# A change to a kernel

A Trainium2 kernel in Tile. Each change is traced through the code before it is run; then its result is given, and at the end why.

## The inputs

From the reference program:

~~~python
D_MODEL = 1024
BATCH = 1
SEQ = 512
DEPTH = 1
ROPE_THETA = 500000.0
NORM_EPS = 1e-6
MLA_HEADS = 8
MLA_NOPE = 64
MLA_ROPE = 32
MLA_V = 64
KV_LORA = 4 * MLA_V
Q_LORA = 3 * KV_LORA
ATTN_Q_BLOCK = 128
MOBA_HEADS = 8
MOBA_HD = 64
MOBA_ROT = MOBA_HD // 4
MOBA_BLOCK = 256
MOBA_TOPK = 3
MOBA_Q_CHUNK = 32
N_GROUPS = 4
EXPERTS_PER_GROUP = 8
N_EXPERTS = N_GROUPS * EXPERTS_PER_GROUP
EXPERT_TOPK = 2
EXPERT_FF = 256
EXPERT_BLOCK = 256
IN_SPLITS = (Q_LORA, KV_LORA, MLA_ROPE,
             MOBA_HEADS * MOBA_HD, MOBA_HEADS * MOBA_HD, MOBA_HEADS * MOBA_HD,
             D_MODEL, D_MODEL)
IN_WIDTH = sum(IN_SPLITS)
kernel_name = 'hybrid_mla_moba_hmoe_block'
_drawn_inputs = setup_inputs
def setup_inputs(seed: int = 0) -> dict:
    key = jax.random.key(seed)
    ks = jax.random.split(key, 20)
    f32 = jnp.float32
    L = DEPTH
    def dense(k, shape, fan_in):
        return jax.random.normal(k, shape, f32) * fan_in ** -0.5
    def gain(k, shape):
        return 1.0 + 0.02 * jax.random.normal(k, shape, f32)
    return {
        'x': jax.random.normal(ks[0], (BATCH, SEQ, D_MODEL), f32),
        'attn_norm': gain(ks[1], (L, D_MODEL)),
        'w_in': dense(ks[2], (L, D_MODEL, IN_WIDTH), D_MODEL),
        'q_norm': gain(ks[3], (L, Q_LORA)),
        'w_uq': dense(ks[4], (L, Q_LORA, MLA_HEADS * (MLA_NOPE + MLA_ROPE)), Q_LORA),
        'kv_norm': gain(ks[5], (L, KV_LORA)),
        'w_ukv': dense(ks[6], (L, KV_LORA, MLA_HEADS * (MLA_NOPE + MLA_V)), KV_LORA),
        'w_o_mla': dense(ks[7], (L, MLA_HEADS * MLA_V, D_MODEL), MLA_HEADS * MLA_V),
        'w_o_moba': dense(ks[8], (L, MOBA_HEADS * MOBA_HD, D_MODEL), MOBA_HEADS * MOBA_HD),
        'w_out': dense(ks[9], (L, D_MODEL, D_MODEL), D_MODEL),
        'ffn_norm': gain(ks[10], (L, D_MODEL)),
        'w_router_group': dense(ks[11], (L, D_MODEL, N_GROUPS), D_MODEL),
        'b_router_group': 0.01 * jax.random.normal(ks[12], (L, N_GROUPS), f32),
        'w_router_expert': dense(ks[13], (L, N_GROUPS, D_MODEL, EXPERTS_PER_GROUP), D_MODEL),
        'b_router_expert': 0.01 * jax.random.normal(ks[14], (L, N_GROUPS, EXPERTS_PER_GROUP), f32),
        'w_exp_gate': dense(ks[15], (L, N_EXPERTS, D_MODEL, EXPERT_FF), D_MODEL),
        'w_exp_up': dense(ks[16], (L, N_EXPERTS, D_MODEL, EXPERT_FF), D_MODEL),
        'w_exp_down': dense(ks[17], (L, N_EXPERTS, EXPERT_FF, D_MODEL), EXPERT_FF),
        'final_norm': gain(ks[18], (D_MODEL,)),
    }
def setup_inputs(seed=0):
    import zlib
    import numpy as np
    out = dict(_drawn_inputs(seed))
    spreads = {}
    factors = {'attn_norm': 4.088,
     'q_norm': 5.575,
     'kv_norm': 8.0,
     'b_router_group': 27.408,
     'b_router_expert': 29.28,
     'final_norm': 8.433,
     'ffn_norm': 8.0}
    for name, (base, spread) in spreads.items():
        noise = np.random.default_rng([zlib.crc32(name.encode()), seed]).standard_normal(out[name].shape)
        drawn = base * np.exp(spread * noise) if base else spread * noise
        out[name] = jnp.asarray(drawn.astype(out[name].dtype))
    for name, factor in factors.items():
        out[name] = (out[name] * factor).astype(out[name].dtype)
    return out
~~~

## The kernel

This version passes the check below. Parts that the changes do not touch are left out, as marked.

~~~python
import math
from contextlib import ExitStack
import numpy as np
import concourse.bass as bass
import concourse.tile as tile
from concourse import mybir
from concourse.masks import make_identity
F32 = mybir.dt.float32
F32R = mybir.dt.float32r
BF16 = mybir.dt.bfloat16
F16 = mybir.dt.float16
I32 = mybir.dt.int32
U32 = mybir.dt.uint32
AF = mybir.ActivationFunctionType
ALU = mybir.AluOpType
AX = mybir.AxisListType
PSUM = bass.MemoryType.PSUM
P = 128
T = 512
NT = T // P
D = 1024
KD = D // P
QL, KVL, KR = 768, 256, 32
CC = QL + KVL + KR
H = 8
EPS = 1e-6
NEG = -1e30
NE = 32
NH = 18
class Layer:
    def __init__(self, ctx, tc, io):
        self.ctx, self.tc, self.nc, self.io = ctx, tc, tc.nc, io
    def evac_split(self, hi, lo, ps):
        nc = self.nc
        nc.scalar.copy(hi, ps)
        nc.vector.tensor_tensor(lo, ps, hi.bitcast(F32), ALU.subtract)
    def rstd(self, ss, n):
        nc = self.nc
        r = self.small.tile([P, 1], F32, name="rstd", tag="rstd", bufs=4)
        nc.gpsimd.tensor_scalar(r, ss, 1.0 / n, EPS, ALU.mult, ALU.add)
        nc.gpsimd.tensor_tensor(r, r, self.mhalf, ALU.pow)
        return r
    def load_split(self, src, shape, gain=None):
        nc = self.nc
        n = int(np.prod(shape))
        raw = self.wp.tile([P, n], F32, name="wraw", tag="wraw")
        hi = self.wp.tile([P, n], F32R, name="whi", tag="whi")
        lo = self.wp.tile([P, n], F32R, name="wlo", tag="wlo")
        rv, hv, lv = (w.rearrange("p (a b) -> p a b", a=shape[0]) for w in (raw, hi, lo))
        nc.sync.dma_start(rv, src)
        if gain is None:
            nc.scalar.copy(hi, raw)
            nc.vector.tensor_tensor(lo, raw, hi.bitcast(F32), ALU.subtract)
        else:
            for k in range(shape[0]):
                g = gain[:, k:k + 1]
                nc.scalar.mul(hv[:, k], rv[:, k], g)
                nc.vector.scalar_tensor_tensor(lv[:, k], rv[:, k], g, hv[:, k].bitcast(F32), ALU.mult, ALU.subtract)
        return hv, lv
    def half(self, name, dt=F32, shape=(2048,)):
        return self.big.tile([P] + list(shape), dt, name=name, tag="big")
    def ktiles(self, name, dt=F32, n=2):
        hs = [self.half(name, dt, (4, T)) for _ in range(n)]
        return hs
    def proj(self, w, groups, act_hi, act_lo, ncols, evac, gain):
        nc = self.nc
        ps = [self.acc.tile([P, 512], F32, name="pacc", tag="acc") for _ in range(NT)]
        ktot = sum(groups)
        k0 = 0
        for nk in groups:
            if self.first_w:
                hi, lo = self.first_w.pop(0)
            else:
                hi, lo = self.load_split(w(k0, nk), (nk, ncols), gain[:, k0:k0 + nk])
            for t in range(NT):
                ts = slice(t * P, (t + 1) * P)
                for k in range(nk):
                    kk = k0 + k
                    nc.tensor.matmul(ps[t][:, :ncols], act_hi[kk // 4][:, kk % 4, ts], hi[:, k], start=kk == 0, stop=False)
                    nc.tensor.matmul(ps[t][:, :ncols], act_hi[kk // 4][:, kk % 4, ts], lo[:, k], start=False, stop=False)
                    nc.tensor.matmul(ps[t][:, :ncols], act_lo[kk // 4][:, kk % 4, ts], hi[:, k], start=False, stop=kk == ktot - 1)
                if kk == ktot - 1:
                    evac(t, ps[t])
            k0 += nk
    def rope(self, dst, src, cc, ss, nh, half, f):
        nc = self.nc
        r = 2 * half
        t1 = self.rw.tile([P, nh, r], F32, name="rope1", tag="rope1", bufs=1)
        t2 = self.rw.tile([P, nh, r], F32, name="rope2", tag="rope2", bufs=1)
        def mul(o, a, b):
            nc.vector.scalar_tensor_tensor(o, a, f, b.unsqueeze(1).to_broadcast([P, nh, b.shape[1]]),
                                           ALU.mult, ALU.mult)
        mul(t1, src, cc)
        mul(t2[:, :, 0:half], src[:, :, half:r], ss[:, 0:half])
        mul(t2[:, :, half:r], src[:, :, 0:half], ss[:, half:r])
        nc.vector.tensor_tensor(dst, t1, t2, ALU.add)
    def setup(self):
        nc, tc, ctx, io = self.nc, self.tc, self.ctx, self.io
        self.const = ctx.enter_context(tc.tile_pool(name="const", bufs=1, side="left"))
        self.small = ctx.enter_context(tc.tile_pool(name="small", bufs=1, side="left"))
        self.big = ctx.enter_context(tc.tile_pool(name="big", bufs=16, side="left"))
        c = self.const
        self.ident = c.tile([P, P], F32, name="ident")
        make_identity(nc, self.ident)
        self.mhalf = c.tile([P, 1], F32, name="mhalf")
        nc.gpsimd.memset(self.mhalf, -0.5)
    def load_consts(self):
        nc, io, c = self.nc, self.io, self.rw
        self.mask = c.tile([P, T], BF16, name="mask", bufs=1)
        nc.gpsimd.dma_start(self.mask, io["mask"])
        self.rt = c.tile([P, NT, 96], F32, name="ropet", bufs=1)
        nc.sync.dma_start(self.rt, io["rope"].rearrange("(t p) c -> p t c", p=P))
        self.ccA = [self.rt[:, t, 0:32] for t in range(NT)]
        self.ssA = [self.rt[:, t, 32:64] for t in range(NT)]
        self.ccB = [self.rt[:, t, 64:80] for t in range(NT)]
        self.ssB = [self.rt[:, t, 80:96] for t in range(NT)]
    def normed_T(self):
        nc, io = self.nc, self.io
        self.hT = (self.ktiles("hThi", F32R), self.ktiles("hTlo", F32R))
        xs = [self.half("xs", F32, (2, D)) for _ in range(2)]
        junk = self.half("junk", F32, (2, D))
        self.ms = self.half("ms")
        g = self.ms[:, 0:2 * KD].rearrange("p (a j) -> p a j", a=2)
        nc.scalar.dma_start(g[:, 0], io["attn_norm"][0].rearrange("(j p) -> p j", p=P))
        nc.scalar.dma_start(g[:, 1, 0:6], io["q_norm"][0].rearrange("(j p) -> p j", p=P))
        nc.scalar.dma_start(g[:, 1, 6:8], io["kv_norm"][0].rearrange("(j p) -> p j", p=P))
        warm = self.mp.tile([P, 512], F32, name="ptr", tag="m")
        for i in range(10):
            nc.tensor.transpose(warm[:, 0:P], self.ident, self.ident)
        self.first_w = []
        with self.tc.manual_schedule(engines={mybir.EngineType.SP}):
            for t in range(NT):
                nc.sync.dma_start(xs[t // 2][:, t % 2], io["x"][0, t * P:(t + 1) * P, :])
                if t < 2:
                    self.first_w.append(self.load_split(self.w_in_view(0, CC // 3)(2 * t, 2), (2, CC // 3),
                                                        g[:, 0, 2 * t:2 * t + 2]))
            self.first_w.append(self.load_split(self.w_in_view(0, CC // 3)(4, 4), (4, CC // 3), g[:, 0, 4:8]))
        self.gx, self.gc = g[:, 0], g[:, 1]
        self.r = self.ms[:, 64:64 + 3 * NT].rearrange("p (a t) -> p a t", a=3)
        for t in range(NT):
            xt = xs[t // 2][:, t % 2]
            self.transpose_split(xt, KD, self.hT, 0, t)
            self.norm_factor(self.r[:, 0, t:t + 1], xt, junk[:, t % 2], D)
    def norm_factor(self, r, x, junk, n):
        nc = self.nc
        nc.scalar.activation(junk, x, AF.Square, accum_out=r)
        nc.gpsimd.tensor_scalar(r, r, 1.0 / n, EPS, ALU.mult, ALU.add)
        nc.gpsimd.tensor_tensor(r, r, self.mhalf, ALU.pow)
    def transpose_split(self, src, nblk, dst, k0, t):
        nc = self.nc
        g = 0
        while g < nblk:
            n = min(4 - (k0 + g) % 4, nblk - g)
            ps = self.mp.tile([P, 512], F32, name="ptr", tag="m")
            for j in range(n):
                nc.tensor.transpose(ps[:, j * P:(j + 1) * P], src[:, (g + j) * P:(g + j + 1) * P], self.ident)
            i, o = divmod(k0 + g, 4)
            hi, lo = (d[i][:, o:o + n, t * P:(t + 1) * P] for d in dst)
            self.evac_split(hi, lo, ps[:, :n * P].rearrange("p (a b) -> p a b", b=P))
            g += n
    def w_in_view(self, c0, nc_):
        w = self.io["w_in"][0]
        def v(k0, nk):
            return w[k0 * P:(k0 + nk) * P, c0:c0 + nc_].rearrange("(j p) f -> p j f", p=P)
        return v
    def mla_compress(self):
        nc = self.nc
        craw = [self.half("craw", F32, (2, D)) for _ in range(2)]
        self.kr = self.ms[:, 128:256].rearrange("p (t c) -> p t c", t=NT)
        W = CC // 3
        for ch in range(3):
            c0 = ch * W
            def evac(t, ps, c0=c0):
                n = min(W, D - c0)
                r = self.r[:, 0, t:t + 1]
                nc.scalar.mul(craw[t // 2][:, t % 2, c0:c0 + n], ps[:, :n], r)
                if n < W:
                    self.rope(self.kr[:, t].unsqueeze(1), ps[:, n:W].unsqueeze(1), self.ccA[t], self.ssA[t], 1, 16, r)
            self.proj(self.w_in_view(c0, W), (4, 4) if ch else (2, 2, 4), *self.hT, W, evac, self.gx)
        self.cT = (self.ktiles("cThi", F32R), self.ktiles("cTlo", F32R))
        junk = self.half("junk2", F32, (2, D))
        for t in range(NT):
            cr = craw[t // 2][:, t % 2]
            self.transpose_split(cr[:, QL:], KVL // P, self.cT, QL // P, t)
            self.transpose_split(cr[:, 0:QL], QL // P, self.cT, 0, t)
            self.norm_factor(self.r[:, 2, t:t + 1], cr[:, QL:D], junk[:, t % 2, QL:D], KVL)
            self.norm_factor(self.r[:, 1, t:t + 1], cr[:, 0:QL], junk[:, t % 2, 0:QL], QL)
        self.Rb = self.ms[:, 512:512 + T]
        ps = self.mp.tile([P, 512], F32, name="ptr", tag="m")
        for t in range(NT):
            nc.tensor.matmul(ps[:, t * P:(t + 1) * P], self.r[:, 0, t:t + 1].to_broadcast([P, P]), self.ident,
                             start=True, stop=True)
        nc.vector.tensor_copy(self.Rb, ps)
    def mla_qkv(self):
        nc, io = self.nc, self.io
        self.V = [self.half("Va", F32, (NT, 512)), None]
        self.kT = self.ktiles("kT")
        self.qT = self.ktiles("qT")
        wkv = io["w_ukv"][0]
        for ch in range(2):
            def evac(t, ps, ch=ch):
                pv = ps.rearrange("p (h c) -> p h c", c=128)
                kc = self.rw.tile([P, 4, 96], F32, name="kc", tag="rw")
                r = self.r[:, 2, t:t + 1]
                nc.vector.tensor_scalar(self.V[0][:, t, ch * 256:(ch + 1) * 256].rearrange("p (h c) -> p h c", c=64),
                                        pv[:, :, 64:128], r, None, ALU.mult)
                nc.scalar.mul(kc[:, :, 0:64], pv[:, :, 0:64], r)
                nc.gpsimd.tensor_copy(kc[:, :, 64:96], self.kr[:, t].unsqueeze(1).to_broadcast([P, 4, 32]))
                self.head_T(kc, self.kT[ch], t)
# ... lines 210 to 212 left out
        for ch in range(2):
            def evac(t, ps, ch=ch):
                pv = ps[:, :384].rearrange("p (h c) -> p h c", c=96)
                qr = self.rw.tile([P, 4, 96], F32, name="qr", tag="rw")
                r = self.r[:, 1, t:t + 1]
                nc.scalar.mul(qr[:, :, 0:64], pv[:, :, 0:64], r)
                self.rope(qr[:, :, 64:96], pv[:, :, 64:96], self.ccA[t], self.ssA[t], 4, 16, r)
                self.head_T(qr, self.qT[ch], t)
            self.proj(lambda k0, nk, ch=ch: wq[k0 * P:(k0 + nk) * P, ch * 384:(ch + 1) * 384]
                      .rearrange("(j p) f -> p j f", p=P), (3, 3), *self.cT, 384, evac, self.gc)
    def head_T(self, src, dst, t):
        nc = self.nc
        ps = self.mp.tile([P, 512], F32, name="ptr", tag="m")
        for h in range(4):
            nc.tensor.transpose(ps[0:96, h * P:(h + 1) * P], src[:, h], self.ident)
        nc.vector.tensor_copy(dst[0:96, :, t * P:(t + 1) * P],
                              ps[0:96].rearrange("p (a b) -> p a b", b=P))
    def moba_qkv(self):
# ... lines 231 to 233 left out
        for which in range(2):
            def evac(t, ps, which=which):
                pv = ps.rearrange("p (h c) -> p h c", c=64)
                qr = self.rw.tile([P, 8, 64], F32, name="qrb", tag="rw")
                r = self.r[:, 0, t:t + 1]
                nc.scalar.mul(qr[:, :, 16:64], pv[:, :, 16:64], r)
                self.rope(qr[:, :, 0:16], pv[:, :, 0:16], self.ccB[t], self.ssB[t], 8, 8, r)
                qf = qr.rearrange("p h c -> p (h c)")
                pt = self.mp.tile([P, 512], F32, name="ptr", tag="m")
                for m in range(4):
                    nc.tensor.transpose(pt[:, m * P:(m + 1) * P], qf[:, m * P:(m + 1) * P], self.ident)
                nc.vector.tensor_copy(self.QB[which][:, :, t * P:(t + 1) * P],
                                      pt.rearrange("p (a b) -> p a b", b=P))
            self.proj(self.w_in_view(CC + which * 512, 512), (4, 4), *self.hT, 512, evac, self.gx)
        def evac_v(t, ps):
            nc.scalar.mul(self.V[1][:, t, :], ps, self.r[:, 0, t:t + 1])
        self.proj(self.w_in_view(CC + 1024, 512), (4, 4), *self.hT, 512, evac_v, self.gx)
    def attention(self, br, pairs):
        nc = self.nc
        self.oT[br] = (self.half("oThi", F32R, (4, T)), self.half("oTlo", F32R, (4, T)))
        scale = (96 if br == 0 else 64) ** -0.5
        for m in pairs:
            O = self.op.tile([P, T], F32, name="O", tag="o")
            for i in range(NT):
                n = (i + 1) * P
                qs = slice(i * P, n)
                S = [self.mp.tile([P, 512], F32, name="S", tag="m") for _ in range(2)]
# ... lines 261 to 269 left out
                PT = []
                for h in range(2):
                    E = self.rw.tile([P, T], F32, name="E", tag="E", bufs=4)
                    mx = self.small.tile([P, 1], F32, name="mx", tag="mx", bufs=8)
                    sm = self.small.tile([P, 1], F32, name="sm", tag="sm", bufs=8)
# ... lines 275 to 278 left out
                    nc.vector.reciprocal(sm, sm)
                    nc.vector.tensor_scalar(E[:, :n], E[:, :n], sm, None, ALU.mult)
                    pt = self.mp.tile([P, 512], F32, name="ptr", tag="m")
                    for k in range(i + 1):
                        nc.tensor.transpose(pt[:, k * P:(k + 1) * P], E[:, k * P:(k + 1) * P], self.ident)
                    ptb = self.rw.tile([P, T], F32, name="PT", tag="PT", bufs=3)
                    if h == 0:
                        nc.scalar.copy(ptb[:, :n], pt[:, :n])
                    else:
                        nc.vector.tensor_copy(ptb[:, :n], pt[:, :n])
                    PT.append(ptb)
                for k in range(i + 1):
                    for h in range(2):
# ... lines 292 to 295 left out
    def gate_T(self, c0):
        nc = self.nc
        G = self.ktiles("gate")
        for ch in range(4):
            hi, lo = self.load_split(self.w_in_view(c0 + ch * 256, 256)(0, KD), (KD, 256), self.gx)
            for dd in range(2):
                d = ch * 2 + dd
                ds = slice(dd * P, (dd + 1) * P)
                ps = self.acc.tile([P, 512], F32, name="pacc", tag="acc")
                for k in range(KD):
                    nc.tensor.matmul(ps, hi[:, k, ds], self.hT[0][k // 4][:, k % 4], start=k == 0, stop=False)
                    nc.tensor.matmul(ps, hi[:, k, ds], self.hT[1][k // 4][:, k % 4], start=False, stop=False)
                    nc.tensor.matmul(ps, lo[:, k, ds], self.hT[0][k // 4][:, k % 4], start=False, stop=k == KD - 1)
                nc.vector.tensor_tensor(G[d // 4][:, d % 4], ps, self.Rb, ALU.mult)
        return G
    def mix(self, Ga, Gb):
        nc, io = self.nc, self.io
        HT = T // 2
        self.mT = [[self.half(n, F32R, (KD, HT)) for _ in range(2)] for n in ("mThi", "mTlo")]
        for ch in range(4):
            cs = slice(ch * 256, (ch + 1) * 256)
            Wa = self.load_split(io["w_o_mla"][0][:, cs].rearrange("(j p) f -> p j f", p=P), (4, 256))
            Wb = self.load_split(io["w_o_moba"][0][:, cs].rearrange("(j p) f -> p j f", p=P), (4, 256))
            for dd in range(2):
                d = ch * 2 + dd
                ds = slice(dd * P, (dd + 1) * P)
                gs = []
                for G, W, br in ((Ga, Wa, 0), (Gb, Wb, 1)):
                    g = G[d // 4][:, d % 4]
                    gs.append(g)
                    nc.scalar.activation(g, g, AF.Sigmoid)
                    ps = self.acc.tile([P, 512], F32, name="pacc", tag="acc")
                    for k in range(4):
                        nc.tensor.matmul(ps, W[0][:, k, ds], self.oT[br][0][:, k], start=k == 0, stop=False)
                        nc.tensor.matmul(ps, W[0][:, k, ds], self.oT[br][1][:, k], start=False, stop=False)
                        nc.tensor.matmul(ps, W[1][:, k, ds], self.oT[br][0][:, k], start=False, stop=k == 3)
                    nc.vector.tensor_tensor(g, g, ps, ALU.mult)
                nc.vector.tensor_tensor(gs[0], gs[0], gs[1], ALU.add)
                for h in range(2):
                    m, hi, lo = gs[0][:, h * HT:(h + 1) * HT], self.mT[0][h][:, d], self.mT[1][h][:, d]
                    nc.scalar.copy(hi, m)
                    nc.vector.tensor_tensor(lo, m, hi.bitcast(F32), ALU.subtract)
    def attn_out(self):
        nc, io = self.nc, self.io
        x2 = [self.half("x2", F32, (2, D)) for _ in range(2)]
        self.x2 = [x2[t // 2][:, t % 2] for t in range(NT)]
        for t in range(NT):
            nc.sync.dma_start(self.x2[t], io["x"][0, t * P:(t + 1) * P, :])
        w = io["w_out"][0].rearrange("(j p) f -> p j f", p=P)
        def mm(ps, t, k, hi, lo):
            ah, al = (self.mT[i][t // 2][:, k, (t % 2) * P:(t % 2 + 1) * P] for i in range(2))
            nc.tensor.matmul(ps, ah, hi, start=k == 0, stop=False)
            nc.tensor.matmul(ps, ah, lo, start=False, stop=False)
            nc.tensor.matmul(ps, al, hi, start=False, stop=k == KD - 1)
        def add(t, ps, cs):
            nc.vector.tensor_tensor(self.x2[t][:, cs], self.x2[t][:, cs], ps, ALU.add)
        ps = [self.acc.tile([P, 512], F32, name="pacc", tag="acc") for _ in range(NT)]
        for g in range(2):
            hi, lo = self.load_split(w[:, 4 * g:4 * g + 4, 0:512], (4, 512))
            for t in range(NT):
                for k in range(4):
                    mm(ps[t], t, 4 * g + k, hi[:, k], lo[:, k])
                if g == 1:
                    add(t, ps[t], slice(0, 512))
        self.hf = [self.bl.tile([P, D], F32, name="hf", tag="t4") for _ in range(3)]
        self.x2T = self.bl.tile([P, D], F32, name="x2T", tag="xg", bufs=2).rearrange("p (h c) -> p h c", h=2)
        ws = [self.load_split(w[:, :, c:c + 256], (KD, 256)) for c in (512, 768)]
        self.junk = self.bl.tile([P, D], F32, name="junk", tag="xg", bufs=2)
        units = [(p, t) for p in range(2) for t in range(NT)]
        self.lg = self.op.tile([P, T], F32, name="O", tag="o")[:, 0:160].rearrange("p (t c) -> p t c", c=40)
        E = mybir.EngineType
        with self.tc.manual_schedule(engines={E.PE, E.DVE, E.Activation}):
            R = {}
            for u in range(len(units) + 2):
                here = u < len(units)
                cur = R.get(u - 1)
                old = R.pop(u - 2, None)
                if here:
                    p, t = units[u]
                    hi, lo = ws[p]
                    ps = self.acc.tile([P, 512], F32, name="pacc", tag="acc")[:, 0:256]
                    for k in range(0, 3):
                        mm(ps, t, k, hi[:, k], lo[:, k])
                if cur:
                    cur.squares()
                    cur.transposes()
                if here:
                    for k in range(3, 6):
                        mm(ps, t, k, hi[:, k], lo[:, k])
                if cur:
                    cur.products()
# ... lines 387 to 390 left out
                if here:
                    for k in range(6, KD):
                        mm(ps, t, k, hi[:, k], lo[:, k])
                    add(t, ps, slice(512 + 256 * p, 768 + 256 * p))
                    R[u] = Route(self, p, t)
# ... lines 396 to 401 left out
    def route_setup(self):
        nc, tc, io, c = self.nc, self.tc, self.io, self.const
        self.dram = dp = self.ctx.enter_context(tc.tile_pool(name="dram", bufs=1, space=bass.MemoryType.DRAM))
        self.hfd = dp.tile([T, D], F32, name="hfd")
        self.Wd = dp.tile([T, NE], F32, name="Wd")
        self.wr = c.tile([P, KD, 40], F32, name="wr")
        nc.gpsimd.memset(self.wr, 0.0)
        nc.sync.dma_start(self.wr[:, :, 0:4], io["w_router_group"][0].rearrange("(j p) g -> p j g", p=P))
        for g in range(4):
            nc.sync.dma_start(self.wr[:, :, 8 + 8 * g:16 + 8 * g],
                              io["w_router_expert"][0, g].rearrange("(j p) e -> p j e", p=P))
        self.gpj = c.tile([P, KD], F32, name="gpj")
        nc.sync.dma_start(self.gpj, io["ffn_norm"][0].rearrange("(p j) -> p j", p=P))
        gcol = c.tile([P, KD], F32, name="gcol")
        nc.sync.dma_start(gcol, io["ffn_norm"][0].rearrange("(j p) -> p j", p=P))
        nc.vector.tensor_scalar(self.gpj, self.gpj, 32.0, None, ALU.mult)
        nc.vector.tensor_scalar(gcol, gcol, 32.0, None, ALU.mult)
        nc.vector.tensor_tensor(self.wr, self.wr, gcol.unsqueeze(2).to_broadcast([P, KD, 40]), ALU.mult)
        self.rb = c.tile([P, 40], F32, name="rb")
        nc.gpsimd.memset(self.rb, -3e38)
        nc.sync.dma_start(self.rb[:, 0:4], io["b_router_group"][0:1, :].to_broadcast([P, 4]))
        nc.sync.dma_start(self.rb[:, 8:40], io["b_router_expert"].rearrange("o g e -> o (g e)")
                          .to_broadcast([P, 32]))
        self.rc = c.tile([P, 33], F32, name="rc")
        nc.sync.dma_start(self.rc, io["rconst"])
        self.iota32 = self.rc[:, 0:32]
        self.slot = self.rc[:, 32:33]
        self.tri = c.tile([P, 2, P], F16, name="tri")
        nc.gpsimd.dma_start(self.tri, io["tri"])
        self.tm = c.tile([P, T], F16, name="tm")
        nc.gpsimd.dma_start(self.tm, io["tm"])
        self.id16 = c.tile([NE, NE], F16, name="id16")
        nc.vector.tensor_copy(self.id16, self.ident[0:NE, 0:NE])
        self.M = c.tile([P, NT, NE], F16, name="M")
        self.Z = c.tile([NE, T], F16, name="Z")
        self.sq = c.tile([P, 2, NT], F32, name="sq")
        self.iotaU = c.tile([P, NE], U32, name="iotaU")
        nc.vector.tensor_copy(self.iotaU, self.iota32)
    def new_w(self):
        i = self.nw % NH
        self.nw += 1
        pool, tag = {10: (self.wp, "wraw"), 11: (self.wp, "wraw"), 12: (self.wp, "whi"),
                     13: (self.wp, "wlo")}.get(i, (self.big, "big"))
        return pool.tile([P, 2048], F32, name="w", tag=tag)
    def load(self, dst, src):
        d = self.nc.sync.dma_start(dst, src)
        if len(self.loads) >= 2:
            self.after(d, self.loads[-2])
        self.loads.append(d)
    def load_w(self, src, how):
        w = self.new_w()
        self.load(w, src.rearrange(how, p=P))
        return w
    def after(self, inst, earlier):
        self.tc.add_manual_dep(_ins(inst), _ins(earlier).name,
                               mybir.DependencyInfo(mybir.DependencyClass.Sync, mybir.DependencyReason.DATA),
                               reason="loads in flight")
    def load_gu(self, q):
        io = self.io
        ws = [[self.load_w(io[n][0, 2 * q + e], "(p j) f -> p (j f)") for e in range(2)]
              for n in ("w_exp_gate", "w_exp_up")]
        return list(zip(*ws))
    def load_d(self, q):
        if q == NE // 2 - 1:
            ws = [self.new_w() for _ in range(2)]
            for h in range(2):
                hs = slice(h * 512, h * 512 + 512)
                for e in range(2):
                    src = self.io["w_exp_down"][0, 2 * q + e].rearrange("(p j) d -> p j d", p=P)
                    self.load(ws[e].rearrange("p (j d) -> p j d", j=2)[:, :, hs], src[:, :, hs])
            return ws
        return [self.load_w(self.io["w_exp_down"][0, 2 * q + e], "(p j) d -> p (j d)") for e in range(2)]
    def slots(self, q, slot):
        nc = self.nc
        ps = self.mp.tile([P, 512], F32, name="ptr", tag="m")
        sel = self.small.tile([NE, 2, 64], F16, name="sel", tag="sel", bufs=3)
        nc.scalar.copy(sel, self.id16[:, 2 * q:2 * q + 2].unsqueeze(2).to_broadcast([NE, 2, 64]))
        nc.tensor.matmul(ps, sel.rearrange("p a b -> p (a b)"), self.Z, start=True, stop=True)
        xf = self.small.tile([P, 1], F32, name="xf", tag="xf", bufs=6)
        nc.vector.scalar_tensor_tensor(ps, ps, slot, self.tm, ALU.is_equal, ALU.mult, accum_out=xf)
        return xf
    def gather(self, q, first=False):
        nc = self.nc
        xf = self.slots(q, self.slot)
        return (xf, *self.gather_rows(xf, first))
    def gather_rows(self, xf, first):
        nc = self.nc
        xi = self.small.tile([P, 1], I32, name="xi", tag="xi", bufs=4)
        nc.gpsimd.tensor_scalar(xi, xf, 1024.0, None, ALU.add)
        xg = self.bl.tile([P, D], F32, name="xg", tag="xg", bufs=2)
        wg = self.bl.tile([P, NE], F32, name="wg", tag="wg", bufs=2)
        if first:
            nc.gpsimd.memset(xg, 0.0)
            nc.gpsimd.memset(wg, 0.0)
        for dst, src in ((xg, self.hfd), (wg, self.Wd)):
            d = nc.gpsimd.indirect_dma_start(out=dst, out_offset=None, in_=src,
                                             in_offset=bass.IndirectOffsetOnAxis(ap=xi, axis=0),
                                             bounds_check=T - 1, oob_is_err=False)
            if src is self.hfd:
                self.gathers.append(d)
        return xg, wg
    def slot_weights(self, q, wg):
        sw = self.small.tile([P, 1], F32, name="sw", tag="sw", bufs=3)
        for e in range(2):
            es = slice(64 * e, 64 * e + 64)
            self.nc.gpsimd.tensor_copy(sw[es], wg[es, 2 * q + e:2 * q + e + 1])
        return sw
    def gathered_T(self, xg, xT, g):
        nc = self.nc
        ps = self.mp.tile([P, 512], F32, name="ptr", tag="m")
        for j in range(4):
            nc.tensor.transpose(ps[:, j * P:(j + 1) * P], xg[:, (g * 4 + j) * P:(g * 4 + j + 1) * P], self.ident)
        gains = self.gpj[:, g * 4:g * 4 + 4]
        n = 2 * (1 - g)
        for j in range(n):
            nc.scalar.mul(xT[:, g * 4 + j], ps[:, j * P:(j + 1) * P], gains[:, j:j + 1])
        nc.vector.tensor_tensor(xT[:, g * 4 + n:g * 4 + 4], ps[:, n * P:].rearrange("p (a b) -> p a b", b=P),
                                gains[:, n:4].unsqueeze(2).to_broadcast([P, 4 - n, P]), ALU.mult)
    def new_xT(self):
        return self.bl.tile([P, D], F32, name="xT", tag="t4").rearrange("p (a b) -> p a b", b=P)
    def gate_up(self, gu, xT, between):
        nc = self.nc
        GU = [self.gp.tile([P, T], F32, name=n, tag=n) for n in ("G", "U")]
        a = self.bl.tile([P, 256], F32, name="a", tag="a", bufs=1)
        ap = a.rearrange("s (j p) -> s p j", p=P)
        for i in range(2):
            for j in range(KD):
                for e in range(2):
                    es = slice(64 * e, 64 * e + 64)
                    nc.tensor.matmul(GU[i][es, 0:256], xT[:, j, es], gu[e][i][:, j * 256:(j + 1) * 256],
                                     start=j == 0, stop=j == KD - 1)
                between(i * KD + j)
            gu_p = GU[i][:, 0:256].rearrange("s (p j) -> s p j", j=2)
            if i == 0:
                nc.scalar.activation(ap, gu_p, AF.Silu)
        nc.vector.tensor_tensor(ap, ap, gu_p, ALU.mult)
        return a, GU[0][:, 256:512]
    def act_T(self, a, ps):
        nc = self.nc
        for j in range(2):
            nc.tensor.transpose(ps[:, j * P:(j + 1) * P], a[:, j * P:(j + 1) * P], self.ident)
        aT = a.rearrange("p (a b) -> p a b", b=P)
        nc.scalar.copy(aT, ps.rearrange("p (a b) -> p a b", b=P))
        return aT
    def down(self, wd, aT, sw, half):
        return self.down_split(self.down_products(wd, aT, half), sw, half)
    def down_products(self, wd, aT, half):
        nc = self.nc
        yp = self.yp.tile([P, 512], F32, name="yp", tag="y")
        for j in range(2):
            for e in range(2):
                es = slice(64 * e, 64 * e + 64)
                nc.tensor.matmul(yp[es], aT[:, j, es], wd[e][:, j * D + half * 512:j * D + half * 512 + 512],
                                 start=j == 0, stop=j == 1)
        return yp
    def down_split(self, yp, sw, half):
        nc = self.nc
        yh, yl = (self.yhl[:, (2 * half + i) * 512:(2 * half + i + 1) * 512] for i in range(2))
        nc.scalar.mul(yh, yp, sw)
        nc.vector.scalar_tensor_tensor(yl, yp, sw, yh.bitcast(F32), ALU.mult, ALU.subtract)
        return yh, yl
    def one_hot(self, q, xf):
        S = self.S[:, q % 2]
        self.nc.vector.tensor_scalar(S, self.tm, xf, None, ALU.is_equal)
        return S
    def combine(self, S, y, half, t):
        nc = self.nc
        hs = slice(half * 512, half * 512 + 512)
        cp = self.cp.tile([P, 512], F32, name="cp", tag="c")
        nc.tensor.matmul(cp, S[:, t * P:(t + 1) * P], y[0], start=True, stop=False)
        nc.tensor.matmul(cp, S[:, t * P:(t + 1) * P], y[1], start=False, stop=True)
        nc.vector.tensor_tensor(self.x2[t][:, hs], self.x2[t][:, hs], cp, ALU.add)
    def experts(self):
        nc, tc = self.nc, self.tc
        NP = NE // 2
# ... lines 577 to 579 left out
        self.yhl = self.wp.tile([P, 2048], F32R, name="yhl", tag="whi")
        self.S = self.wp.tile([P, 4, T], F32R, name="S2", tag="wlo")[:, 0:2]
        with tc.manual_schedule(engines={mybir.EngineType.PE}):
# ... lines 583 to 587 left out
            for g in range(2):
                self.gathered_T(xg[0][1], xT[0], g)
            S, y, todo = None, None, []
            for q in range(NP):
                if q > 0 and q + 2 < NP:
# ... lines 593 to 598 left out
                def some(n):
                    for _ in range(min(n, len(todo))):
                        self.combine(S, y[todo[0][0]], *todo[0])
                        todo.pop(0)
                a = self.gate_up(wgu.pop(q), xT.pop(q), lambda j: some(1) if j % 2 and 3 <= j <= 13 else None)
                if q + 1 < NP:
                    xT[q + 1] = self.new_xT()
# ... lines 606 to 609 left out
                S = self.one_hot(q, xg.pop(q)[0])
                dn = wd.pop(q)
                y = [None, None]
                todo = [(h, t) for h in range(2) for t in range(NT)]
                if q == NP - 1:
# ... lines 615 to 618 left out
    def last(self, S, dn, aT, sw):
        E = mybir.EngineType
        self.out = [self.big.tile([P, 2, D], F32, name="fin", tag="big") for _ in range(2)]
        with self.tc.manual_schedule(engines={E.DVE, E.Activation}):
            yp = [self.down_products(dn, aT, h) for h in range(2)]
            y = [self.down_split(yp[0], sw, 0), None]
            self.combine(S, y[0], 0, 0)
            y[1] = self.down_split(yp[1], sw, 1)
# ... lines 627 to 635 left out
    def load_final(self):
        nc = self.nc
        self.fin = self.big.tile([P, 2, D], F32, name="fin", tag="big")
        nc.sync.dma_start(self.fin[:, 0], self.io["final_norm"].unsqueeze(0).to_broadcast([P, D]))
    def final_squares(self, t):
        ss = self.small.tile([P, 1], F32, name="ss", tag="ss", bufs=4)
        self.nc.scalar.activation(self.fin[:, 1], self.x2[t], AF.Square, accum_out=ss)
        self.rf[t] = self.rstd(ss, D)
    def final_scale(self, t):
        o = self.out[t // 2][:, t % 2]
        self.nc.vector.scalar_tensor_tensor(o, self.x2[t], self.rf[t], self.fin[:, 0], ALU.mult, ALU.mult)
        self.nc.sync.dma_start(self.io["out"][0, t * P:(t + 1) * P, :], o)
    def count_blocks(self):
        nc, c = self.nc, self.const
        ps = self.mp.tile([P, 512], F32, name="ptr", tag="m")
        for u in range(NT):
            nc.tensor.matmul(ps[0:1, 0:NE], self.tri[:, 1, 0:1], self.M[:, u], start=u == 0, stop=u == NT - 1)
        most, nb, ge = (c.tile([1, n], F32, name=m) for m, n in (("most", 1), ("nb", 1), ("ge", NE)))
        nc.vector.tensor_reduce(most, ps[0:1, 0:NE], AX.X, ALU.max)
        nc.vector.scalar_tensor_tensor(ge, self.iota32[0:1], 64.0, most.to_broadcast([1, NE]), ALU.mult, ALU.is_lt,
                                       accum_out=nb)
        self.nblk = c.tile([1, 1], I32, name="nblk")
        nc.vector.tensor_copy(self.nblk, nb)
    def overflow(self):
        nc, tc, io, c = self.nc, self.tc, self.io, self.const
        n = nc.values_load(self.nblk, min_val=0, max_val=T // 64, skip_runtime_bounds_check_because="at most 512 tokens")
        with tc.If(n > 1):
# ... lines 663 to 666 left out
            zd = self.dram.tile([NE, T], F16, name="Zd")
            nc.sync.dma_start(zd, self.Z)
            nc.gpsimd.tensor_copy(slot, self.slot)
            with tc.For_i(1, n):
                nc.gpsimd.tensor_scalar(slot, slot, 64.0, None, ALU.add)
                for e in range(2):
                    nc.gpsimd.memset(ecol[64 * e:64 * e + 64], float(e))
                with tc.For_i(0, NE, 2) as e0:
                    self.overflow_pair(e0, ov, zb, slot, ecol, zd)
            for t in range(NT):
                self.final_squares(t)
                self.final_scale(t)
    def overflow_pair(self, e0, ov, zb, slot, ecol, zd):
        nc, io = self.nc, self.io
        for e in range(2):
            es = slice(64 * e, 64 * e + 64)
            for i, n in enumerate(("w_exp_gate", "w_exp_up", "w_exp_down")):
                nc.sync.dma_start(ov[3 * e + i], io[n][0, bass.ds(e0 + e, 1)].rearrange("o (p j) f -> p (o j f)", p=P))
            nc.sync.dma_start(zb[es], zd[bass.ds(e0 + e, 1)].to_broadcast([64, T]))
        xf = self.small.tile([P, 1], F32, name="xf", tag="xf", bufs=6)
        hit = self.mp.tile([P, 512], F32, name="ptr", tag="m")
        nc.vector.scalar_tensor_tensor(hit, zb, slot, self.tm, ALU.is_equal, ALU.mult, accum_out=xf)
        xg, wg = self.gather_rows(xf, True)
        sw = self.small.tile([P, 1], F32, name="sw", tag="sw", bufs=3)
# ... lines 691 to 696 left out
        S = self.one_hot(0, xf)
# ... lines 698 to 701 left out
    def run(self):
# ... lines 703 to 705 left out
        PS = dict(space=PSUM, reuse_waits="tile")
        SB = dict(reuse_waits="tile")
        self.wp = ctx.enter_context(tc.tile_pool(name="wp", bufs=2, side="right", **SB))
        with ExitStack() as a:
            self.acc = a.enter_context(tc.tile_pool(name="acc", bufs=4, **PS))
            self.mp = a.enter_context(tc.tile_pool(name="mp", bufs=3, **PS))
            self.op = a.enter_context(tc.tile_pool(name="op", bufs=1, **PS))
            with tc.tile_pool(name="rw", bufs=2, side="left", **SB) as self.rw:
# ... lines 714 to 721 left out
            self.bl = ctx.enter_context(tc.tile_pool(name="bl", bufs=3, side="left", **SB))
# ... lines 723 to 726 left out
        self.gp = ctx.enter_context(tc.tile_pool(name="gp", bufs=1, **PS))
        self.yp = ctx.enter_context(tc.tile_pool(name="yp", bufs=2, **PS))
        self.cp = ctx.enter_context(tc.tile_pool(name="cp", bufs=2, **PS))
        self.mp = ctx.enter_context(tc.tile_pool(name="mp2", bufs=2, **PS))
        self.experts()
        self.overflow()
def _ins(x):
    return getattr(x, "ins", x)
class Route:
    def __init__(self, L, p, t):
        self.L, self.nc, self.p, self.t = L, L.nc, p, t
        self.x2, self.hf = L.x2[t], L.hf[t % 3]
        self.cols = ((0, 768), (768, D))[p]
        self.ts = slice(t * P, (t + 1) * P)
    def tmp(self, name, shape, dt=F32):
        return self.L.small.tile([P] + shape, dt, name=name, tag=name, bufs=3)
    def squares(self):
        nc, L = self.nc, self.L
        c0, c1 = self.cols
        ss = L.sq[:, self.p, self.t:self.t + 1]
        nc.scalar.activation(L.junk[:, c0:c1], self.x2[:, c0:c1], AF.Square, accum_out=ss)
        if self.p == 0:
            nc.gpsimd.tensor_scalar(ss, ss, EPS * D, None, ALU.add)
    def transposes(self):
        nc, L = self.nc, self.L
        self.xT = []
        c0, c1 = self.cols
        for a in range(c0, c1, 512):
            n = min(512, c1 - a)
            ps = L.mp.tile([P, 512], F32, name="ptr", tag="m")
            for j in range(n // P):
                nc.tensor.transpose(ps[:, j * P:(j + 1) * P], self.x2[:, a + j * P:a + (j + 1) * P], L.ident)
            xT = L.x2T[:, (a // 512 + self.p) % 2, 0:n]
            nc.scalar.copy(xT, ps[:, 0:n])
            self.xT += [(a // P + j, xT[:, j * P:(j + 1) * P]) for j in range(n // P)]
    def products(self):
        L = self.L
        self.lg = L.lg[:, self.t]
        for j, xT in self.xT:
            self.nc.tensor.matmul(self.lg, xT, L.wr[:, j], start=j == 0 and self.t == 0, stop=j == KD - 1,
                                  skip_group_check=True)
# ... lines 768 to 772 left out
        self.lv = self.tmp("lv", [40])
# ... lines 774 to 783 left out
    def choose_experts(self):
        nc, L = self.nc, self.L
        self.v8, vi = self.tmp("v8", [8]), self.tmp("vi", [8], U32)
        nc.vector.max(self.v8, self.es)
        nc.vector.max_index(vi, self.v8, self.es)
        self.Mk = self.tmp("Mk", [2, NE])
        nc.vector.tensor_tensor(self.Mk, L.iotaU.unsqueeze(1).to_broadcast([P, 2, NE]),
                                vi[:, 0:2].unsqueeze(2).to_broadcast([P, 2, NE]), ALU.is_equal)
        nc.vector.tensor_tensor(L.M[:, self.t], self.Mk[:, 0], self.Mk[:, 1], ALU.add)
        self.f = self.tmp("f", [8])
        nc.gpsimd.tensor_scalar(self.f[:, 0:1], self.g8[:, 0:1], -1.0, None, ALU.mult)
        nc.gpsimd.tensor_scalar(self.f[:, 1:2], self.v8[:, 0:1], -1.0, None, ALU.mult)
    def normed(self):
        nc, L = self.nc, self.L
        hv, xv = self.hf.rearrange("t (j p) -> t p j", p=P), self.x2.rearrange("t (p j) -> t p j", p=P)
        nc.scalar.mul(hv, xv, self.r)
        L.hf_done = (nc.scalar if self.t == NT - 1 else nc.gpsimd).dma_start(L.hfd[self.ts], self.hf)
    def ranks(self):
        nc, L, t = self.nc, self.L, self.t
        zp = L.acc.tile([P, 512], F32, name="zp", tag="acc")
        for u in range(t + 1):
            nc.tensor.matmul(zp[0:NE, 0:P], L.M[:, u], L.tri[:, int(u < t)], start=u == 0, stop=u == t)
        nc.scalar.copy(L.Z[:, self.ts], zp[0:NE, 0:P])
    def weights(self):
# ... lines 808 to 815 left out
        W = self.tmp("W", [NE])
# ... lines 817 to 821 left out
    def tab(half):
        e = (-np.arange(half, dtype=np.float32) / np.float32(half)).astype(np.float32)
        inv = np.power(np.float32(500000.0), e).astype(np.float32)
        ang = np.arange(T, dtype=np.float32)[:, None] * inv[None, :]
        c, s = np.cos(ang).astype(np.float32), np.sin(ang).astype(np.float32)
        return [c, c, -s, s]
# ... lines 828 to 841 left out
INS = ("x", "attn_norm", "w_in", "q_norm", "w_uq", "kv_norm", "w_ukv", "w_o_mla", "w_o_moba", "w_out",
       "ffn_norm", "w_router_group", "b_router_group", "w_router_expert", "b_router_expert",
       "w_exp_gate", "w_exp_up", "w_exp_down", "final_norm")
def body(tc, io):
    with ExitStack() as ctx:
        L = Layer(ctx, tc, io)
        L.setup()
        L.run()
def kernel(**inputs):
# ... lines 851 to 855 left out
    arrays, io = {}, {}
    for n, a in data.items():
        arrays[f"in_{n}_dram"] = a = np.ascontiguousarray(a)
        io[n] = nc.dram_tensor(f"in_{n}_dram", a.shape, mybir.dt.from_np(a.dtype), kind="ExternalInput").ap()
    io["out"] = nc.dram_tensor("out_0_dram", (1, T, D), F32, kind="ExternalOutput").ap()
# ... lines 861 to 865 left out
~~~

## The check

Each version is built for the chip and then run in the instruction-level simulator with its race detector on. The run must end, and the outputs must be finite and agree with the reference within bounds. A version can fail by a data race, a semaphore race, a deadlock, NaN or inf, wrong values, a read of memory that it has not written, or a refusal by the build. The simulator fills memory that was never written with NaN and refuses most reads of bytes that still belong to an earlier tile. Tile gives a tile its slot at its first write; tiles of one tag take their slots in the order in which the code first writes them, while other ready work may be reordered; a deadlock over slots is found when the kernel is built.

## Change 1, to the kernel above

~~~diff
--- before.py
+++ after.py
@@ -40,23 +40,25 @@
         nc.gpsimd.tensor_scalar(r, ss, 1.0 / n, EPS, ALU.mult, ALU.add)
         nc.gpsimd.tensor_tensor(r, r, self.mhalf, ALU.pow)
         return r
-    def load_split(self, src, shape, gain=None):
-        nc = self.nc
-        n = int(np.prod(shape))
-        raw = self.wp.tile([P, n], F32, name="wraw", tag="wraw")
-        hi = self.wp.tile([P, n], F32R, name="whi", tag="whi")
-        lo = self.wp.tile([P, n], F32R, name="wlo", tag="wlo")
-        rv, hv, lv = (w.rearrange("p (a b) -> p a b", a=shape[0]) for w in (raw, hi, lo))
-        nc.sync.dma_start(rv, src)
+    def load_raw(self, src, shape):
+        raw = self.wp.tile([P, *shape], F32, name="wraw", tag="wraw")
+        self.nc.sync.dma_start(raw, src)
+        return raw
+    def split(self, raw, gain=None):
+        nc = self.nc
+        hi = self.wp.tile(list(raw.shape), F32R, name="whi", tag="whi")
+        lo = self.wp.tile(list(raw.shape), F32R, name="wlo", tag="wlo")
         if gain is None:
             nc.scalar.copy(hi, raw)
             nc.vector.tensor_tensor(lo, raw, hi.bitcast(F32), ALU.subtract)
         else:
-            for k in range(shape[0]):
+            for k in range(raw.shape[1]):
                 g = gain[:, k:k + 1]
-                nc.scalar.mul(hv[:, k], rv[:, k], g)
-                nc.vector.scalar_tensor_tensor(lv[:, k], rv[:, k], g, hv[:, k].bitcast(F32), ALU.mult, ALU.subtract)
-        return hv, lv
+                nc.scalar.mul(hi[:, k], raw[:, k], g)
+                nc.vector.scalar_tensor_tensor(lo[:, k], raw[:, k], g, hi[:, k].bitcast(F32), ALU.mult, ALU.subtract)
+        return hi, lo
+    def load_split(self, src, shape, gain=None):
+        return self.split(self.load_raw(src, shape), gain)
     def half(self, name, dt=F32, shape=(2048,)):
         return self.big.tile([P] + list(shape), dt, name=name, tag="big")
     def ktiles(self, name, dt=F32, n=2):
@@ -122,25 +124,31 @@
         self.ms = self.half("ms")
         g = self.ms[:, 0:2 * KD].rearrange("p (a j) -> p a j", a=2)
         nc.scalar.dma_start(g[:, 0], io["attn_norm"][0].rearrange("(j p) -> p j", p=P))
+        nc.scalar.copy(self.ms[:, 16:17], self.mhalf)
+        warm = self.mp.tile([P, 512], F32, name="ptr", tag="m")
+        for i in range(12):
+            nc.tensor.transpose(warm[:, 0:P], self.ident, self.ident)
+        E = mybir.EngineType
+        groups = ((0, 2), (2, 2), (4, 4))
+        with self.tc.manual_schedule(engines={E.SP, E.Activation, E.DVE}):
+            raw = []
+            for t in range(NT):
+                nc.sync.dma_start(xs[t // 2][:, t % 2], io["x"][0, t * P:(t + 1) * P, :])
+                if t != 2:
+                    k, n = groups[len(raw)]
+                    raw.append(self.load_raw(self.w_in_view(0, CC // 3)(k, n), (n, CC // 3)))
+            self.first_w = []
+            for t in range(NT):
+                if t < 2:
+                    self.first_w.append(self.split(raw[t], g[:, 0, 2 * t:2 * t + 2]))
+                self.transpose_split(xs[t // 2][:, t % 2], KD, self.hT, 0, t)
+        self.first_w.append(self.split(raw[2], g[:, 0, 4:8]))
         nc.scalar.dma_start(g[:, 1, 0:6], io["q_norm"][0].rearrange("(j p) -> p j", p=P))
         nc.scalar.dma_start(g[:, 1, 6:8], io["kv_norm"][0].rearrange("(j p) -> p j", p=P))
-        warm = self.mp.tile([P, 512], F32, name="ptr", tag="m")
-        for i in range(10):
-            nc.tensor.transpose(warm[:, 0:P], self.ident, self.ident)
-        self.first_w = []
-        with self.tc.manual_schedule(engines={mybir.EngineType.SP}):
-            for t in range(NT):
-                nc.sync.dma_start(xs[t // 2][:, t % 2], io["x"][0, t * P:(t + 1) * P, :])
-                if t < 2:
-                    self.first_w.append(self.load_split(self.w_in_view(0, CC // 3)(2 * t, 2), (2, CC // 3),
-                                                        g[:, 0, 2 * t:2 * t + 2]))
-            self.first_w.append(self.load_split(self.w_in_view(0, CC // 3)(4, 4), (4, CC // 3), g[:, 0, 4:8]))
         self.gx, self.gc = g[:, 0], g[:, 1]
         self.r = self.ms[:, 64:64 + 3 * NT].rearrange("p (a t) -> p a t", a=3)
         for t in range(NT):
-            xt = xs[t // 2][:, t % 2]
-            self.transpose_split(xt, KD, self.hT, 0, t)
-            self.norm_factor(self.r[:, 0, t:t + 1], xt, junk[:, t % 2], D)
+            self.norm_factor(self.r[:, 0, t:t + 1], xs[t // 2][:, t % 2], junk[:, t % 2], D)
     def norm_factor(self, r, x, junk, n):
         nc = self.nc
         nc.scalar.activation(junk, x, AF.Square, accum_out=r)
~~~

### Trace

1. The diff, hunk by hunk.
   - `load_split` becomes `load_raw` (one `wraw` tile and an SP DMA) plus `split` (`whi` and `lo` tiles, ScalarE and VectorE work). Tiles are now 3-D, `[P, a, b]`, instead of flat with rearranged views. Pool `wp`, bufs=2, tags `wraw`, `whi`, `wlo`.
   - `normed_T` gains `nc.scalar.copy(self.ms[:, 16:17], self.mhalf)`, and the warm-up transposes go from 10 to 12 and move ahead of the q_norm and kv_norm DMAs.
   - SP order stays x0, raw0, x1, raw1, x2, x3, raw2, now inside a manual schedule over SP, Activation and DVE.
   - The splits of raw0 and raw1 and all `transpose_split` calls move into that block. The split of raw2 follows it.
   - The q_norm and kv_norm DMAs move after the block. The `norm_factor` calls move into a loop of their own.

2. Shapes in the new loader. `CC = 768+256+32 = 1056`, so `CC // 3 = 352`. The first tile is `[128, 2, 352]`, and the third `[128, 4, 352]`. The source view `"(j p) f -> p j f"` gives `[128, nk, 352]`, the same. Other printed callers pass `(4, 256)`, `(4, 512)`, `(KD, 256)`, and through `proj` `(nk, ncols)`, all two numbers, as the old `"p (a b) -> p a b"` required. The largest is 8*256 or 4*512, 2048 elements or 8 KiB, which `new_w` also asks of these tags. No slot grows.

3. Do consumers index the new tiles as they did the views? `proj` reads `hi[:, k]`, which is `[128, ncols]`. `gate_T` reads `hi[:, k, ds]`, and `mix` reads `W[0][:, k, ds]`. The row strides in a contiguous 3-D tile equal those of the old view. `raw.shape[1]` is 2 or 4 in the first block, equal to the old `shape[0]`. `split` takes `list(raw.shape)`; slices of tiles are asked for `.shape` in `rope`, while the shape of a whole tile object is a small builder question. Slicing of 3-D tiles already occurs in `transpose_split`, and `bitcast` of such slices in `evac_split`. Dtypes remain F32 for raw and F32R for hi and lo.

4. Group indices on the SP loop. At t=0, `len(raw)` is 0 and (k, n) = (0, 2). At t=1 it is (2, 2). At t=2 nothing is loaded. At t=3 `len(raw)` is 2, giving (4, 4). The gains are `g[:, 0, 0:2]`, `g[:, 0, 2:4]`, then `g[:, 0, 4:8]`. `proj` for ch=0 uses groups (2, 2, 4) and pops in the same order, so k rows 0-1, 2-3 and 4-7 each meet their own gains.

5. Third `wraw` tile against two slots. raw0 and raw1 hold both slots. The DMA of raw2 needs the slot of raw0, but raw0's readers, in `self.split(raw[t], ...)`, are traced after that DMA. Is this a cycle? A release depends on all accessors of a tile, and slots are given out when scheduling runs at the exit of the context, so tracing order alone does not bind. The readers are on Activation and DVE; the DMA is on SP. On SP it is the last entry of the block, behind x3, so raw2 blocks none of the x loads. split(raw0) needs raw0's DMA, g[:, 0] and a free `whi` and `wlo` slot. None of those waits on raw2. The kernel before the change has the same shape in `whi`: its third `hi` was traced before `proj` traced the matmuls that read the first. That shows a late-traced reader is counted. The wait resolves after split(raw0).

6. Would the block order Activation or DVE into a cycle? The Activation list is: mul k=0, 1 of split 0; two hi copies for t=0; two muls of split 1; two hi copies for t=1; then t=2 and t=3. DVE has the matching subtracts. hi0 and hi1 fill both `whi` slots, lo0 and lo1 both `wlo` slots. A third pair inside the block would need the first group of `proj` matmuls, but those need hT for all t, including t=3's copies. Placed before those copies it would close a loop. The code puts `self.split(raw[2], g[:, 0, 4:8])` after the block, and hT is complete by then. The chain is: block ends, `proj` group 0 reads hi0 and lo0 for four t, release, split 2 writes. No link runs backwards.

7. Can raw2's split stall something group 0 needs? Behind it in the code are the ACT DMAs of q_norm and kv_norm and the Squares. Group 0 matmuls wait on hT, hi0, lo0 and four `acc` tiles, bufs=4. They do not wait on r; only `evac` does, after the last group. So even if the Squares sat behind split 2, split 2 would still get its slots first. The same holds for DVE.

8. PSUM tag "m", bufs=3: warm, then two `ptr` tiles per t, eight in all. The warm tile is written 12 times in `[:, 0:P]` by PE and read by nobody; it is released after the last write. Each `ptr` is filled by PE, then read by ACT for hi and DVE for lo. `lo` reads `hi`, so within a tile ACT comes first, and different tiles hold different banks. The Trainium skill's PSUM page makes simultaneous access by two engines to one bank and quadrant an error; hi precedes lo through the data dependency, and PE's refill waits for the release. At tile four the slot wait is on warm's last transpose or an earlier evacuation, all ahead in the block order.

9. The new ACT copy. `g` takes `ms[:, 0:16]`; `r` takes 64:76, `kr` 128:256, `Rb` 512:1024. Column 16 belongs to none of these printed views. Its source `mhalf` is written in `setup` by `nc.gpsimd.memset(self.mhalf, -0.5)`. It is F32 SBUF to F32 SBUF, legal on ScalarE, with the semaphore inserted by the dependency tracking.

10. Moved gain loads. `g[:, 1]` is columns 8:16, first read through `self.gc` in `mla_qkv`, after `normed_T`. Both DMAs are traced before that read, so it carries a wait. `g[:, 0]` is loaded before the block, so split 0 has a written gain; the block contains nothing that this DMA waits on.

11. Moved norm factors. `junk[:, t % 2]` is written at t=0 and again at t=2, both by ACT Square and never read: tracked WAW. `xs` has readers on PE and ACT, both before `xs` is released. `self.r` is assigned before its loop and before `mla_compress`. Big slots: hT 4, xs 2, junk 1, ms 1 make 8 of 16; craw 2, cT 4 and junk2 reach 15. First-write order stays ms, xs, hT, junk.

12. Left out: parts of `run`, including where `load_consts` is called, and lines 210 to 212 of `mla_qkv`. They are not guessed at.

13. Weighing. The arithmetic is unchanged in value, and no operand changes legality. The riskiest new access is the raw2 DMA into raw0's slot ahead of raw0's traced readers. It closes because `split(raw[0])` lies on other engines, free of any wait on raw2, and the release counts all accessors. The remaining doubt is the builder's handling of that order and of `raw.shape`. The forecast is a pass.

Verdict before the run: it passes the check (chance of passing: 88 in 100).

### Result

The version passed the check.

## Why change 1 passed

A near version deadlocked:

~~~text
DeadlockException: Deadlock detected!
Tile sel_4558 (needed by I-4559, InstTensorCopy from kernel.py::486) is waiting for a slot of tag 'sel' (without tag= or offset=, a tile's tag is its name) of pool 'small' (bufs=3); all of that tag's slots are held by sel_4391, sel_4409, sel_4457.
Tile whi_161 (needed by I-163, InstActivation from kernel.py::57) is waiting for a slot of tag 'whi' (without tag= or offset=, a tile's tag is its name) of pool 'wp' (bufs=2); all of that tag's slots are held by whi_121, whi_141.
Tile ptr_192 (needed by I-193, InstMatmult from kernel.py::164) is waiting for a slot of tag 'm' of pool 'mp' (bufs=3); all of that tag's slots are held by ptr_171, ptr_178, ptr_185.
[cut]
~~~

From that version to this one:

~~~diff
--- before.py
+++ after.py
@@ -140,8 +140,8 @@
             self.first_w = []
             for t in range(NT):
-                if t < 3:
-                    k, n = groups[t]
-                    self.first_w.append(self.split(raw[t], g[:, 0, k:k + n]))
+                if t < 2:
+                    self.first_w.append(self.split(raw[t], g[:, 0, 2 * t:2 * t + 2]))
                 self.transpose_split(xs[t // 2][:, t % 2], KD, self.hT, 0, t)
+        self.first_w.append(self.split(raw[2], g[:, 0, 4:8]))
         nc.scalar.dma_start(g[:, 1, 0:6], io["q_norm"][0].rearrange("(j p) -> p j", p=P))
         nc.scalar.dma_start(g[:, 1, 6:8], io["kv_norm"][0].rearrange("(j p) -> p j", p=P))
~~~

The riskiest place is the third split. `hi` and `lo` come from tags `whi` and `wlo` with two slots each, and the first two splits fill them. The third pair needs the group 0 matmuls of `proj` to finish with the first pair over all four `t`, and those matmuls read `hT` at every `t`. The line `self.first_w.append(self.split(raw[2], g[:, 0, 4:8]))` therefore stands after the manual block, behind every hi and lo copy into `hT` on Activation and DVE.

In the near version the condition `if t < 3:` put that split into the Activation and DVE order before the copies of t=2. The message shows it: `whi_161`, needed by an `InstActivation`, waits while `whi_121` and `whi_141` hold both slots. `ptr_192` waits on the three `m` tiles, likely the two of t=2 and the first of t=3, whose evacuations stand behind the stuck split. The `sel` line is likely only later work held up by the same stall.

The deciding rule comes from code and message together: a fixed engine order must not place a slot's waiter ahead of work that the slot's release depends on.

On a chip. No chip run of this version is shown, and a pass in the simulator leaves that open.

The trace in hindsight. Step 6 decided it: it named the `whi` and `wlo` slots, the need for `hT` at all four `t`, and the loop that a third split inside the block, placed before the copies of t=3, would close. The near version's message shows that stall. Step 7 rightly adds that group 0 needs nothing behind the third split. The counts recompute: eight `ptr` tiles, 8 then 15 of 16 `big` slots, 2048 elements at most among the printed callers. Step 3 left a guess open, the `.shape` of a whole tile; the pass settles it. Step 5 held that the `raw2` DMA traced ahead of the readers of `raw0` resolves, and step 13 kept a doubt about the builder's handling of that order; the pass settles that the build accepts it. Step 12 set the left-out lines of `run` and `mla_qkv` aside.

To carry over. When tile-allocating work moves into a manually scheduled block, count the slots of each tag. For the first request beyond them, check that what releases a slot needs nothing placed later in the same engine's fixed order.
